# A change to a kernel

A Trainium2 kernel in Tile. Each change is traced through the code before it is run; then its result is given, and at the end why.

## The inputs

From the reference program:

~~~python
D_MODEL = 1024
BATCH = 1
SEQ = 256
DEPTH = 1
HEAD_DIM = 64
DA_HEADS = 8
DA_V_DIM = 2 * HEAD_DIM
NSA_HEADS = 16
NSA_GROUPS = 2
NSA_HPG = NSA_HEADS // NSA_GROUPS
CMP_BLOCK = 32
CMP_STRIDE = 16
CMP_HIDDEN = 256
SLC_BLOCK = 64
SLC_TOPN = 16
WIN = 512
Q_BLOCK = 128
SLC_Q_BLOCK = 64
D_FF = 2816
ROPE_THETA = 10000.0
EPS = 1e-6
NEG_INF = -1e30
FORCE_SCORE = 1e9
DA_QK_W = DA_HEADS * 2 * HEAD_DIM
DA_V_W = DA_HEADS * DA_V_DIM
NSA_Q_W = NSA_HEADS * HEAD_DIM
NSA_KV_W = NSA_GROUPS * HEAD_DIM
NSA_GATE_W = 3 * NSA_HEADS
IN_WIDTHS = (DA_QK_W, DA_QK_W, DA_V_W, NSA_Q_W) + (NSA_KV_W,) * 6 + (NSA_GATE_W, D_MODEL, D_MODEL)
D_IN = sum(IN_WIDTHS)
DEPTH_2 = 2
N_A_LAYERS = DEPTH_2 // 2
N_B_LAYERS = DEPTH_2 - N_A_LAYERS
CONV_WIDTH = 31
N_HEADS = 16
HEAD_DIM_2 = D_MODEL // N_HEADS
D_FF_2 = 4 * D_MODEL
D_PLE = 256
NEG_BIG = -1e30
_drawn_inputs = setup_inputs
def setup_inputs(seed=0):
    out = dict(first_inputs(seed))
    for name, value in second_inputs(seed + 1).items():
        if name != "x":
            out[name + "_2"] = value
    return out
def setup_inputs(seed=0):
    import zlib
    import numpy as np
    out = dict(_drawn_inputs(seed))
    spreads = {}
    factors = {'da_head_norm': 2.89,
     'cmp_pos': 3.552,
     'ffn2_norm': 3.022,
     'mix_norm_2': 3.41,
     'conv_b_pw1_2': 8.0,
     'conv_b_dw_2': 4.125,
     'conv_ln_g_2': 3.139,
     'conv_ln_b_2': 8.0,
     'conv_b_pw2_2': 2.698,
     'kv_norm_2': 5.931,
     'ple_norm_2': 8.0}
    for name, (base, spread) in spreads.items():
        noise = np.random.default_rng([zlib.crc32(name.encode()), seed]).standard_normal(out[name].shape)
        drawn = base * np.exp(spread * noise) if base else spread * noise
        out[name] = __import__('jax').numpy.asarray(drawn.astype(out[name].dtype))
    for name, factor in factors.items():
        out[name] = (out[name] * factor).astype(out[name].dtype)
    return out
~~~

## The kernel

This version passes the check below. Parts that the changes do not touch are left out, as marked.

~~~python
import math
from contextlib import ExitStack
import numpy as np
import concourse.bass as bass
import concourse.tile as tile
from concourse import mybir
F32 = mybir.dt.float32
F32R = mybir.dt.float32r
BF16 = mybir.dt.bfloat16
AF = mybir.ActivationFunctionType
ALU = mybir.AluOpType
AX = mybir.AxisListType
P = 128
T = 256
D = 1024
KD = D // P
DFF = 2816
KF = DFF // P
DFF2 = 4096
KF2 = DFF2 // P
HD = 64
EPS = 1e-6
NEG = -1e30
TAPS = 31
LAGS = 11
AHEAD = 2
WARM = 10
WIDE = 6
LATE = (1, 2)
LEAD = 1
EARLY = (2, 2)
KEEP = (16, 16)
LAG = (0, 1, 3)
SEQ = "x0 q0 x1 h0 h1 h2 h3 h4 q1 h5 q2 h6 v0 h7 q3 g c v1"
UNITS = "c0 n0 n1 d0 n2 n3 n4 d1 d2 n5 d3 n6 n7 n8 c1 n9 d4 n10 n11 d5 n12 n13 d6 n14 n15 d7"
PLAN = "p0 p1 q4 g2 p2 q5 p3 q6 g2 g2 q7 p4 g2 p5 p6 g2 g2 p7 g4"
FIRST = 0
SECOND = 12
W = (2, 1, 1)
GRP = 4
NB = 7
PRE = 4
PVN = (3, 5, 3, 1)
PREAT = (3, 4, 5, 6)
NCW = 3
REST = TAPS + 1 - 2 * LAGS
PIECE = {"conv": 8, "mix": 8, "att": 8}
CH = 8
NCH = 440
NRAW = 5
NHL = 4
NT = {"work": {"acc": 2, "sq": 2, "R": 3}, "mix": {"t": 6, "u": 2, "e": 2}, "all": {"t": 5, "u": 3, "th": 2, "e": 3}}
NBIG = 4
NA = 40
NM = {"mix": {"y": 16, "qk": 6}, "fox": {"y": 16}}
NH = 3
BANKS = {"mm": 2, "s": 2, "pt": 2, "at": 2}
CYCLE = {"mix": ["mm", "at"], "fox": ["mm", "at", "s"], "foxh": ["mm"], "foxv": ["s"], "foxp": ["mm", "at"], "conv": ["mm", "at", "s"], "ffn": ["mm", "at", "s"], "end": ["mm", "at"], "wo": ["mm", "at", "s"], "att": ["mm"], "wnsa": ["mm", "mm", "at", "at"], "wout": ["mm", "at"], "pw2": ["mm", "at", "s"]}
ATT = "at"
NP1, NP0, NPTH = 4, 3, 7
NS = "AADD"
FOX = "f0 x0 v1 f1 p0 p1 p2 p3 p4 p5 p6 p7 e1"
FXLEAD = 2
FSECOND = 12
FFIRST = 8
FLAG = (0, 1)
NKH = 4
KC = "DA"
FW = (2.25, 0.5, 1.5)
FS = "DD"
LAM_INIT = 0.8 - 0.6 * math.exp(-0.3 * 0)
COLS = [
# ... lines 73 to 75 left out
COLW = KD * len(COLS)
def rope_perm():
    m = np.arange(HD)
    return ((m % 32) // 16) * 32 + (m // 32) * 16 + m % 16
def shape_consts():
# ... lines 81 to 90 left out
    causal = np.where(q[None, :] <= q[:, None], f(0), f(NEG))
    ident = np.eye(P, dtype=f)
    n = np.arange(16)
    cm = np.zeros((P, 2, 16), f)
# ... lines 95 to 99 left out
    return np.concatenate(
        [cosT, sinT, causal, ident, cm.reshape(P, 32), cm01.reshape(P, 32)], axis=1
    ).astype(f)
CONSTW = 2 * T + 2 * P + 64
class Kern:
    def __init__(self, ctx, tc, ap):
        self.tc, self.nc, self.ap = tc, tc.nc, ap
        pool = lambda name, bufs, **k: ctx.enter_context(tc.tile_pool(name=name, bufs=bufs, **k))
        self.cp = pool("consts", 1)
        self.rawp = pool("raw", NRAW)
        self.hip = pool("hi", NHL)
        self.lop = pool("lo", NHL)
        self.actp = pool("act", NA)
        self.wk = pool("work", 2)
# ... lines 114 to 121 left out
    def nm(self, s="t"):
        self.n += 1
        return f"{s}{self.n}"
    def a(self, dt=F32):
        return self.actp.tile([P, T], dt, tag="a", name=self.nm("a"))
    def w(self, shape, tag, bufs=2, dt=F32):
        return self.wk.tile(shape, dt, tag=tag, bufs=bufs, name=self.nm(tag))
    def phase(self, name):
        if self.ph is not None:
            self.ph.close()
        if name == "ffn0":
            self.taps.close()
        self.ph = ExitStack()
        self.cycle = CYCLE.get(name, CYCLE["ffn"])
        self.stage = name
        self.name = name
        self.pp = self.ph.enter_context(self.tc.tile_pool(name=name, bufs=2, reuse_waits="pool"))
        if name == "f2w2":
            self.taps = ExitStack()
            self.tp = self.taps.enter_context(self.tc.tile_pool(name="taps", bufs=1, side="right"))
    def p(self, shape, tag, bufs, dt=F32):
        return self.pp.tile(shape, dt, tag=tag, bufs=bufs, name=self.nm(tag))
    def m(self, tag, dt=F32):
        return self.p([P, T], tag, NM[self.name][tag], dt)
    def h(self, dt=F32):
        return self.p([P, T], "h", NH, dt)
    def t(self, tag):
        n = NT.get(self.name, NT["all"])
        if tag in n:
            return self.p([P, T], tag, n[tag])
        return self.wk.tile([P, T], F32, tag=tag, bufs=NT["work"][tag], name=self.nm(tag))
    def big(self, dt=F32):
        return self.p([P, 512], "big", NBIG, dt)
    def bank(self, tag="mm"):
        if tag == "mm":
            self.turn += 1
            tag = self.cycle[self.turn % len(self.cycle)]
        return self.ps.tile([P, 512], F32, tag=tag, bufs=BANKS[tag], name=self.nm(tag))
    def weight(self, name, k, c0, width):
        need = math.ceil(width / P)
        if self.used + need > CH:
            self.next_chunk()
        u = self.used
        self.blocks.append((self.chunk, u * P, name, k, c0, width))
        self.used += need
        s = slice(u * P, u * P + width)
        return self.hi[:, s], self.lo[:, s]
    def next_chunk(self):
        if not self.ready:
            self.prefetch()
        self.used = 0
        self.chunk, self.hi, self.lo = self.ready.pop(0)
    def raw_chunk(self):
        self.loaded += 1
        raw = self.rawp.tile([P, CH * P], F32, tag="raw", name=self.nm("raw"))
        self.nc.sync.dma_start(raw, self.ap["wts"][self.loaded])
        return self.loaded, raw
    def raw_weight(self, c, u, name, k, width):
        self.blocks.append((c[0], u * P, name, k, 0, width))
        return c[1][:, u * P : u * P + width]
    def prefetch(self, two=False):
# ... lines 183 to 185 left out
        raw = self.rawp.tile([P, CH * P], F32, tag="raw", name=self.nm("raw"))
# ... lines 187 to 191 left out
        hi = self.hip.tile([P, CH * P], F32R, tag="hi", name=self.nm("hi"))
        lo = self.lop.tile([P, CH * P], F32R, tag="lo", name=self.nm("lo"))
        piece = PIECE.get(self.stage, 4)
        h = piece * P
        def high(i):
            s = slice(i * h, (i + 1) * h)
            nc.scalar.activation(hi[:, s], raw[:, s], AF.Copy)
        def low(i):
            s = slice(i * h, (i + 1) * h)
            nc.vector.tensor_tensor(lo[:, s], raw[:, s], hi[:, s].bitcast(F32), op=ALU.subtract)
        self.ready.append((chunk, hi, lo))
        n = CH // piece
        if two:
# ... lines 205 to 210 left out
    def mm3(self, out, pairs, first=True, last=True):
        nc = self.nc
        n = len(pairs)
        for i, ((sh, sl), (mh, ml)) in enumerate(pairs):
            nc.tensor.matmul(out, sh, mh, start=(first and i == 0), stop=False)
            nc.tensor.matmul(out, sh, ml, start=False, stop=False)
            nc.tensor.matmul(out, sl, mh, start=False, stop=(last and i == n - 1))
    def dense(self, name, c0, X, width=P):
        b = self.bank()
        out = b[:width, :T]
        self.mm3(out, [(self.weight(name, k, c0, width), X[k]) for k in range(len(X))])
        return out
    def dense_steps(self, name, c0, X, done):
        out = self.bank()[:, :T]
        for k in range(len(X)):
            self.mm3(out, [(self.weight(name, k, c0, P), X[k])], k == 0, k == len(X) - 1)
            if k == len(X) - 1:
                done(out)
            yield
    def early_steps(self, name, n, X, outs):
        out = outs[n] = self.bank()[:, :T]
        for k in range(KD):
            while len(X) <= k:
                yield False
            self.mm3(out, [(self.weight(name, k, n * P, P), X[k])], k == 0, k == KD - 1)
            yield
    def fill(self, n):
        while n > 0 and self.line:
            try:
                if next(self.line[0][1]) is False:
                    return
                n -= 1
                self.left -= 1
            except StopIteration:
                self.line.pop(0)
    def finish(self, key):
        while any(k == key for k, _ in self.line):
            if self.line[0][0] == key:
                for _ in self.line[0][1]:
                    self.left -= 1
                self.line.pop(0)
            else:
                self.fill(1)
    def put(self, key, steps, n):
        self.line.append((key, steps))
        self.left += n
    def pipeline(self, units, start, second, lag, w, keep):
        gens = [start(units[0])]
        self.fill(second)
        n = len(units)
        points = 3 * (n + lag[-1])
        def fill(weight):
            nonlocal points
            last = points <= 3 * (lag[-1] + 1)
            left = self.left - (0 if last else keep)
            self.fill(round(weight * left / max(points - (0 if last else 3 * (lag[-1] + 1)), 1)))
            points -= 1
        for i in range(n + lag[-1]):
# ... lines 269 to 277 left out
            fill(w[2])
    def split(self, src, scale=1.0, hi=None, lo=None, m=None):
        nc = self.nc
        if m:
            hi, lo = self.m(m, F32R), self.m(m, F32R)
        hi = self.a(F32R) if hi is None else hi
        lo = self.a(F32R) if lo is None else lo
        if isinstance(scale, float) and scale == 1.0:
            nc.scalar.activation(hi, src, AF.Copy)
            nc.vector.tensor_tensor(lo, src, hi.bitcast(F32), op=ALU.subtract)
        else:
            nc.scalar.mul(hi, src, scale)
            nc.vector.scalar_tensor_tensor(
                lo, src, scale, hi.bitcast(F32), op0=ALU.mult, op1=ALU.subtract
            )
        return hi, lo
    def col(self, name, k):
        i = COLS.index(name) * KD + k
        return self.cols[:, i : i + 1]
    def square_into(self, acc, x, last=False):
        nc = self.nc
        if not acc:
            acc = [self.t("acc")]
            nc.scalar.activation(acc[0], x, AF.Square)
        else:
            sq = self.t("sq")
            nc.scalar.activation(sq, x, AF.Square)
            if last:
                return [acc[0], sq]
            nc.vector.tensor_tensor(acc[0], acc[0], sq, op=ALU.add)
        return acc
    def col_sums(self, parts, tag="pt", b=None):
        b = self.bank(tag) if b is None else b
        for t in range(2):
            for i, p in enumerate(parts):
                self.ins = self.nc.tensor.matmul(
                    b[:, t : t + 1], p[:, t * P : (t + 1) * P], self.ones[:, 0:1],
                    start=(i == 0), stop=(i == len(parts) - 1),
                )
        return b[:, 0:2]
    def rsqrt(self, v, n):
        y = self.w([P, 16], "rs_y", 3)[:, :n]
        self.nc.gpsimd.tensor_tensor(y, v, self.mhalf[:, :n], op=ALU.pow)
        return y
    def mean_eps(self, s, n, count):
        v = self.w([P, 16], "rs_v", 3)[:, :n]
        self.nc.vector.tensor_scalar(v, s, 1.0 / count, EPS, op0=ALU.mult, op1=ALU.add)
        return v
    def broadcast(self, rcol, copy=True):
        nc = self.nc
        b = self.bank("pt")
        for t in range(2):
            d = self.w([P, P], "diag", 4)
            nc.vector.tensor_scalar(d, self.ident, rcol[:, t : t + 1], None, op0=ALU.mult)
            self.ins = nc.tensor.matmul(b[:, t * P : (t + 1) * P], self.ones, d, start=True, stop=True)
        if not copy:
            return b[:, :T]
        R = self.t("R")
        nc.vector.tensor_copy(R, b[:, :T])
        return R
    def stats(self, acc):
        r = self.rsqrt(self.mean_eps(self.col_sums(acc), 2, D), 2)
        return r, self.broadcast(r)
    def setup(self):
        nc, ap = self.nc, self.ap
        self.phase("w2")
        self.cols = self.cp.tile([P, COLW], F32, name="cols")
        nc.sync.dma_start(self.cols, ap["cols"])
        x0 = [self.p([P, 2, T], "x0", 4) for _ in range(4)]
        for k in range(4):
            nc.sync.dma_start(x0[k], ap["xT"][:, 2 * k : 2 * k + 2])
            if k == 0:
                self.next_chunk()
        self.x = [x0[k // 2][:, k % 2] for k in range(KD)]
        self.mhalf = self.cp.tile([P, 16], F32, name="mhalf")
        nc.vector.memset(self.mhalf, -0.5)
        nc.scalar.activation(self.w([P, 16], "warm", 1), self.mhalf, AF.Tanh)
        self.cst = self.cp.tile([P, CONSTW], F32, name="cst")
        for _ in range(AHEAD):
            self.prefetch()
        nc.sync.dma_start(self.cst, ap["cst"])
        self.cos = self.cst[:, 0:T]
        self.sin = self.cst[:, T : 2 * T]
        o = 2 * T
        self.ident = self.cst[:, o + P : o + 2 * P]
        self.cm = self.cst[:, o + 2 * P : o + 2 * P + 32].rearrange("p (t n) -> p t n", t=2)
        self.cm01 = self.cst[:, o + 2 * P + 32 : o + 2 * P + 64].rearrange("p (t n) -> p t n", t=2)
        self.ones = self.cp.tile([P, P], F32, name="ones")
        nc.vector.memset(self.ones, 1.0)
        b = self.bank("pt")[:, :P]
        for i in range(WARM):
            nc.tensor.matmul(b, self.ones, self.ones, start=(i == 0), stop=(i == WARM - 1))
        self.identb = self.cp.tile([P, P], BF16, name="identb")
        nc.vector.tensor_copy(self.identb, self.ident)
        self.maskb = self.cp.tile([P, P], BF16, name="maskb")
        nc.vector.tensor_copy(self.maskb, self.cst[:, o : o + P])
        self.maskb2 = self.cp.tile([P, 2, P], BF16, name="maskb2")
        for i in range(2):
            nc.vector.tensor_copy(self.maskb2[:, i], self.maskb)
    def feed(self, x, gains, acc, last):
        parts = [self.split(x, g) for g in gains]
        return self.square_into(acc, x, last), parts
    def tap_matrices(self):
        nc = self.nc
        self.dwm = {}
        todo = [(n, g) for n in range(KD) for g in range(2)][2 * KD - NB :]
        tab = self.tp.tile([P, NB, LAGS, 2], F32, name="dwt")
        nc.gpsimd.dma_start(tab, self.ap["dwt"])
        mask = self.tp.tile([P, HD], F32, name="dmask")
        def start():
            nc.vector.tensor_tensor(mask, self.ident[:, :HD], self.ident[:, HD:], op=ALU.add)
        def one(i, key):
            w = self.tp.tile([P, LAGS, P], F32, tag="dw", bufs=NB, name=self.nm("dw"))
            m = bass.AP(tensor=mask.tensor, offset=mask.offset, ap=[list(mask.ap[0]), [0, 2 * LAGS], [1, HD]])
            t = tab[:, i].rearrange("p l r -> p (l r)")
            nc.vector.tensor_tensor(
                w.rearrange("p l (r c) -> p (l r) c", r=2), m, self.bc(t, 2, HD), op=ALU.mult
            )
            self.dwm[key] = w
        return [start] + [lambda i=i, key=key: one(i, key) for i, key in enumerate(todo)]
    def swiglu(self, w1, w3, w2, X, R, after):
        nc = self.nc
        if w2 != "w2":
            self.phase(w2)
        H = []
        steps = self.tap_matrices() if w2 == "f2w2" else []
        for j in range(KF):
            b1, b3 = self.bank(), self.bank()
            o1, o3 = b1[:, :T], b3[:, :T]
            self.mm3(o1, [(self.weight(w1, k, j * P, P), X[k]) for k in range(KD)])
            self.mm3(o3, [(self.weight(w3, k, j * P, P), X[k]) for k in range(KD)])
            u = self.t("u")
            nc.vector.tensor_tensor(u, o1, R, op=ALU.mult)
            th = self.t("th")
            nc.scalar.activation(th, u, AF.Tanh, scale=0.5)
            nc.vector.scalar_tensor_tensor(u, th, 1.0, u, op0=ALU.add, op1=ALU.mult)
            h = self.t("t")
            ins = nc.vector.tensor_tensor(h, u, o3, op=ALU.mult)
            if steps and j >= 2:
                with self.tc.issue_after(ins.ins):
                    steps.pop(0)()
            H.append(self.split(h, 1.0, self.p([P, T], "H", 2 * KF, F32R), self.p([P, T], "H", 2 * KF, F32R)))
        Rq = self.t("R")
        nc.vector.tensor_scalar(Rq, R, 0.25, None, op0=ALU.mult)
        for n in range(KD):
            o = self.dense(w2, n * P, H)
            t = self.t("e")
            nc.vector.tensor_tensor(t, o, Rq, op=ALU.mult)
            x = self.a()
            nc.vector.tensor_tensor(x, t, self.x[n], op=ALU.add)
            self.x[n] = x
            after(n, x)
    def normed(self, gains):
        st = {"acc": None, "X": [[] for _ in gains]}
        def after(n, x):
            st["acc"], s = self.feed(x, [self.col(g, n) for g in gains], st["acc"], n == KD - 1)
            for i, v in enumerate(s):
                st["X"][i].append(v)
        return after, st
    def mix(self, X, rc, R, after):
# ... lines 438 to 442 left out
        RC = self.p([P, T], "RC", 1)
        RS = self.p([P, T], "RS", 1)
        nc.vector.scalar_tensor_tensor(RC, R, 0.125, self.cos, op0=ALU.mult, op1=ALU.mult)
        nc.vector.scalar_tensor_tensor(RS, R, 0.125, self.sin, op0=ALU.mult, op1=ALU.mult)
        shuf = list(range(16, 32)) + list(range(16))
        def rope(src, C, S):
            c = self.t("t")
            nc.vector.tensor_tensor(c, src, C, op=ALU.mult)
            s = self.t("t")
            nc.vector.stream_shuffle(s, src, shuf)
            nc.vector.tensor_tensor(s, s, S, op=ALU.mult)
            return c, s
        KH, KL = [], []
        V = self.p([P, 2, 4, HD], "VS", 1)
        G = self.p([P, 2, 48], "G", 1)
        def KV():
# ... lines 459 to 461 left out
            for b in range(2):
# ... lines 463 to 465 left out
                for g in range(2):
                    r = slice(g * HD, (g + 1) * HD)
                    for half in (g, 1 - g):
                        d = slice(half * HD, (half + 1) * HD)
                        nc.scalar.activation(KH[g][d, b], c[r], AF.Copy)
                        nc.vector.tensor_tensor(KL[g][d, b], c[r], KH[g][r, b].bitcast(F32), op=ALU.subtract)
            wv = [self.weight("vsvwg", k, 0, 2 * P + 48) for k in range(4)]
            bks = [self.bank() for _ in range(2)]
# ... lines 474 to 521 left out
        def hidden(r):
            if r == 0:
                self.hid = self.bank("s")[:, :P]
            c = self.raw_chunk()
            for i in (2 * r, 2 * r + 1):
                w = [self.raw_weight(c, 4 * (i % 2) + 2 * kv, f"cw1_{kv}", i, T) for kv in range(2)]
                for q in range(4):
                    nc.tensor.matmul(
                        self.hid[q * 32 : q * 32 + 32], Xc[q // 2][:, i], w[q // 2][:, q % 2 * P : q % 2 * P + P],
                        start=(i == 0), stop=(i == 15),
                    )
        def gelu():
            x = self.h()[:, :P]
            nc.scalar.activation(x, self.hid, AF.Copy)
            x2 = self.h()[:, :P]
            nc.vector.tensor_tensor(x2, x, x, op=ALU.mult)
            nc.vector.tensor_scalar(x2, x2, 0.044715, 1.0, op0=ALU.mult, op1=ALU.add)
            nc.vector.tensor_tensor(x2, x2, x, op=ALU.mult)
            nc.scalar.activation(x2, x2, AF.Tanh, scale=math.sqrt(2.0 / math.pi))
            nc.vector.scalar_tensor_tensor(x, x2, 1.0, x, op0=ALU.add, op1=ALU.mult)
            return x
        def compress_out(ge):
            tb = self.bank("pt")
            nc.tensor.transpose(tb[:, :P], ge, self.ident)
            tb = tb[:, :P].rearrange("p (v k n) -> p v k n", v=2, k=2)
            hT = self.w([P, 2, 30], "hT", 1)
            nc.vector.tensor_copy(hT, tb[:, 0, :, :30])
            for k in range(2):
                for g in range(2):
                    nc.scalar.activation(hTr[:, k, g, :, :15], self.bc(tb[:, 1, k, g * 15 : g * 15 + 15], 1, 4), AF.Copy)
            b = self.bank(ATT)
            for k in range(2):
# ... lines 554 to 572 left out
        def q_proj(j):
            def done(o):
                raw = self.a()
                nc.scalar.activation(raw, o, AF.Copy)
                c, s = rope(raw, self.cos, self.sin)
                nc.vector.tensor_tensor(c, c, s, op=ALU.add)
                q = self.p([P, 2, T], "QS", 8, F32R)
                for i in range(2):
                    r, d = slice(i * HD, (i + 1) * HD), slice((1 - i) * HD, (2 - i) * HD)
                    nc.scalar.activation(q[r, i], c[r], AF.Copy)
                    nc.vector.tensor_tensor(q[d, i], c[r], q[r, i].bitcast(F32), op=ALU.subtract)
                Qraw.append(raw)
                Qrope.append(q)
            yield from self.dense_steps("qns", j * P, X, done)
        def run(steps):
            for _ in steps:
                pass
        Vd = [self.a() for _ in range(8)]
        def v_proj(name, dest, X, rc, half):
            yield from self.v_steps(name, X, half, bks := [])
            for t in range(2):
                for i in range(2):
                    nc.scalar.mul(dest[half * 4 + t * 2 + i], bks[t][:, i * T : (i + 1) * T], rc[:, t : t + 1])
        KV()
        for step in SEQ.split():
            kind, n = step[0], int(step[1:] or 0)
            if kind == "x":
# ... lines 600 to 611 left out
        def cmp_unit(g):
            Pcs = []
            for t in range(2):
# ... lines 615 to 624 left out
                sb3 = sb[:, :P].rearrange("p (h n) -> p h n", h=8)
                nc.vector.tensor_tensor(sc, sb3, self.bc(self.cm[:, t], 1, 8), op=ALU.add)
                mx = self.w([P, 8], "mx", 2)
                nc.vector.tensor_reduce(mx, sc, axis=AX.X, op=ALU.max)
                nc.vector.tensor_tensor(sc, sc, self.bc(mx, 2, 16), op=ALU.subtract)
                nc.scalar.activation(sc, sc, AF.Exp, scale=rc[:, t : t + 1])
                dn = self.w([P, 8], "dn", 2)
# ... lines 632 to 634 left out
                nc.vector.tensor_tensor(dn, dn, g0, op=ALU.mult)
                nc.vector.tensor_tensor(sc, sc, self.bc(dn, 2, 16), op=ALU.mult)
                nc.vector.tensor_tensor(
                    Pc[:, :, :15], sc[:, :, :15], self.bc(self.cm01[:, t, :15], 1, 8), op=ALU.mult
# ... lines 639 to 653 left out
        Y = []
        def nsa_scores(h):
            j, half, g = h // 2, h % 2, h // 8
            E = []
# ... lines 658 to 684 left out
        def nsa_unit(h):
# ... lines 686 to 688 left out
            PT = [self.transposed3((p1[:, i, :P], p1[:, i, P:], p0[:, i])) for i in range(2)]
# ... lines 690 to 723 left out
            def query(o):
                raw = self.t("e")
                nc.scalar.activation(raw, o, AF.Copy)
                c, s = rope(raw, self.cos, self.sin)
                q = self.m("qk")
                nc.vector.tensor_tensor(q, c, s, op=ALU.add)
                Qd.append(q)
            def key(o):
                c, s = rope(o, RC, RS)
                k = self.m("qk")
                nc.vector.tensor_tensor(k, c, s, op=ALU.add)
                Kd.append(k)
            yield from self.dense_steps("qda", h * P, X, query)
            yield from self.dense_steps("kda", h * P, X, key)
        def v_at(dest, t, c0, w):
            half, c = divmod(c0, 512)
            i, c = divmod(c, T)
            return dest[half * 4 + t * 2 + i][:, c : c + w]
        O = []
# ... lines 743 to 745 left out
        def da_unit(h):
# ... lines 747 to 755 left out
            AT = self.transposed(p1)
# ... lines 757 to 785 left out
        TA, TB = [], []
        def gate(name, n):
            def done(o):
                u = self.t("u")
                nc.vector.tensor_tensor(u, o, R, op=ALU.mult)
                if name == "ga":
                    self.gt = self.p([P, 2, T], "QS", 8)
                t = self.gt[:, 0 if name == "ga" else 1]
                nc.scalar.activation(t, u, AF.Tanh, scale=0.5)
                (TA if name == "ga" else TB).append(t)
            yield from self.dense_steps(name, n * P, X, done)
        self.stage = "att"
        self.cycle = CYCLE["att"]
        self.line, self.left = [], 0
        pending = [("ga", j) for j in range(KD)]
        units = [(u[0], int(u[1:])) for u in UNITS.split()]
        NEED = {}
# ... lines 803 to 827 left out
        def start(u):
            kind, n = u
            for j in range(KD):
                if ("q", j) in NEED.get(u, ()):
                    self.finish(("q", j))
                if ("d", j) in NEED.get(u, ()):
                    self.finish(("d", j))
            if kind == "d" and n % 4 == 0 and any(k == ("v", n // 4) for k, _ in self.line):
                self.finish(("v", n // 4))
            g = {"n": nsa_unit, "d": da_unit, "c": cmp_unit}[kind](n)
            next(g)
            return g
# ... lines 840 to 846 left out
        YD = [self.split(o) for o in O]
        M = []
# ... lines 849 to 867 left out
    def v_steps(self, name, X, half, bks):
        nc = self.nc
        bks.extend(self.bank() for _ in range(2))
        for k in range(KD):
            wk = self.weight(name, k, half * 512, 512)
            for t in range(2):
# ... lines 874 to 878 left out
                if (k, t) != (KD - 1, 1):
                    yield
    def bc(self, v, axis, n):
        ap = [list(e) for e in v.ap]
        ap.insert(axis, [0, n])
        return bass.AP(tensor=v.tensor, offset=v.offset, ap=ap)
    def scores(self, sets):
# ... lines 886 to 898 left out
        return banks
    def softmax(self, b, rcol):
        nc = self.nc
        m3 = self.w([P, 3], "m3", 4)
# ... lines 903 to 913 left out
        pt = self.p([P, 4 * P], "P1", NP1)[:, : 3 * P]
# ... lines 915 to 924 left out
    def transposed3(self, A):
        nc = self.nc
        tb = self.bank("pt")
        for o, a in enumerate((A[2], A[0], A[1])):
            nc.tensor.transpose(tb[:, o * P : (o + 1) * P], a, self.ident)
        pt = self.p([P, 3 * P], "PTh", NPTH)
        nc.scalar.activation(pt, tb[:, : 3 * P], AF.Copy)
        return pt
    def transposed(self, A):
        return self.transposed3([A[:, i * P : (i + 1) * P] for i in range(3)])
    def residual(self, o, n, after):
        x = self.a()
        self.nc.vector.tensor_tensor(x, o, self.x[n], op=ALU.add)
        self.x[n] = x
        after(n, x)
    def ple_loads(self, i):
        X = []
        for k in range(2):
            t = self.t("e")
            self.nc.scalar.dma_start(t, self.ap["pT"][i * 2 + k])
            X.append(t)
        return X
    def ple_value(self, i, n, X):
        o = self.dense(f"pp_{i}", n * P, X)
        t = self.a()
        self.nc.scalar.mul(t, o, 0.5)
        return t
    def ffn(self, i, X, R, after):
        nc = self.nc
        self.phase(f"ffn{i}")
        H = []
# ... lines 956 to 963 left out
        nc.vector.tensor_tensor(R2, R, R, op=ALU.mult)
# ... lines 965 to 969 left out
    def ple(self, i, X, R, pv, after):
        nc = self.nc
        self.stage = f"ple{i}"
        for n in range(KD):
            o = self.dense(f"pg_{i}", n * P, X)
            u = self.t("u")
            nc.vector.tensor_tensor(u, o, R, op=ALU.mult)
            nc.scalar.activation(u, u, AF.Tanh, scale=0.5)
            t = self.t("th")
            nc.vector.scalar_tensor_tensor(t, u, 1.0, pv[n], op0=ALU.add, op1=ALU.mult)
            self.residual(t, n, after)
    def conv(self, X, R, after):
# ... lines 982 to 998 left out
        U = []
        acc = acc2 = None
# ... lines 1001 to 1050 left out
        def stats(n, v, back):
            nonlocal acc, acc2
            nc.vector.tensor_tensor(v, v, back, op=ALU.add)
            if n == 0:
                b = self.bank("pt")
                nc.tensor.matmul(b[:, :T], nmean, v, start=True, stop=True)
                self.shift = self.p([P, T], "cm0", 1)
                nc.vector.tensor_copy(self.shift, b[:, :T])
                v0 = v
                v = self.a()
                nc.vector.tensor_tensor(v, v0, self.shift, op=ALU.add)
                acc = self.t("acc")
                nc.vector.tensor_copy(acc, v)
            else:
                if n < KD - 1:
                    nc.vector.tensor_tensor(acc, acc, v, op=ALU.add)
            acc2 = self.square_into(acc2, v, n == KD - 1)
            U.append(v)
# ... lines 1069 to 1080 left out
        XP = [self.split(t) for t in self.ple_loads(0)]
# ... lines 1082 to 1084 left out
        def value():
            pv.append(self.ple_value(0, len(pv), XP))
        ys, lasts = [], [None, None]
        def centre(n):
            nc.vector.tensor_tensor(U[n], U[n], ML, op=ALU.subtract)
        def act(n):
            v = U[n]
            nc.vector.tensor_tensor(v, v, RL, op=ALU.mult)
            t = self.t("t")
            nc.scalar.activation(t, v, AF.Tanh, scale=gh[:, n : n + 1], bias=bh[:, n : n + 1])
            y = self.p([P, T], "cy", 4)
            if n < 2:
                nc.vector.tensor_scalar(y, v, self.col("ln_g", n), self.col("ln_b", n), op0=ALU.mult, op1=ALU.add)
            else:
                nc.scalar.activation(y, v, AF.Identity, scale=self.col("ln_g", n), bias=self.col("ln_b", n))
            ts.append(t)
            ys.append(y)
        def gated(n):
            y = ys[n]
            nc.vector.scalar_tensor_tensor(y, ts[n], 1.0, y, op0=ALU.add, op1=ALU.mult)
            S.append((self.a(F32R), self.a(F32R)))
            lasts[0] = nc.scalar.activation(S[n][0], y, AF.Copy)
        def rest(n):
            lasts[1] = nc.vector.tensor_tensor(S[n][1], ys[n], S[n][0].bitcast(F32), op=ALU.subtract)
        while len(pv) < PVN[0]:
            value()
        engines = {mybir.EngineType.DVE, mybir.EngineType.Activation}
        with self.tc.manual_schedule(engines=engines):
            b = self.bank("pt")
            s1 = self.col_sums([acc, U[-1]], b=b)
            s2 = self.col_sums(acc2, b=b[:, 2:])
            with self.tc.issue_after(self.ins.ins):
                while len(pv) < PVN[1]:
                    value()
            mu = self.w([P, 2], "r1", 1)
            nc.vector.tensor_scalar(mu, s1, 1.0 / D, None, op0=ALU.mult)
            m2 = self.w([P, 2], "r2", 1)
            nc.vector.tensor_tensor(m2, mu, mu, op=ALU.mult)
            v = self.mean_eps(s2, 2, D)
            nc.vector.tensor_tensor(v, v, m2, op=ALU.subtract)
            r = self.rsqrt(v, 2)
            ML = self.broadcast(mu, False)
            with self.tc.issue_after(self.ins.ins):
                while len(pv) < PVN[2]:
                    value()
            RL = self.broadcast(r, False)
# ... lines 1131 to 1134 left out
            for n in range(KD + LATE[1]):
# ... lines 1136 to 1139 left out
                if n == PVN[3]:
                    with self.tc.issue_after(rl.ins):
                        while len(pv) < KD:
                            value()
                if 0 <= n - LATE[0] < KD:
# ... lines 1145 to 1152 left out
        def done(n, o):
            t = self.t("e")
            nc.scalar.activation(t, o, AF.Identity, bias=self.col("pw2_b", n), scale=0.5)
            self.residual(t, n, after)
        outs = [self.bank()[:, :T] for _ in range(WIDE)]
        with self.tc.issue_after(lasts[0].ins), self.tc.issue_after(lasts[1].ins):
            for k in range(KD):
                for n, o in enumerate(outs):
                    self.mm3(o, [(self.weight("pw2", k, n * P, P), S[k])], k == 0, k == KD - 1)
            for n in range(KD):
                done(n, outs[n] if n < WIDE else self.dense("pw2", n * P, S))
        return pv
    def fox(self, Xk, rc, R, after):
# ... lines 1166 to 1174 left out
        nc.vector.tensor_scalar(tri, self.maskb, 0.0, None, op0=ALU.is_lt)
        nc.vector.tensor_tensor(tri, tri, self.ident, op=ALU.add)
        KB = [self.p([P, 2, T], "kb", NKH, F32R) for _ in range(NKH)]
        QB = [self.p([P, 2, T], "qb", NKH, F32R) for _ in range(NKH)]
        for k in KB:
            nc.gpsimd.memset(k.bitcast(F32), 0.0)
        sel = self.p([P, 16], "sel", 1)
        nc.vector.tensor_tensor(sel, self.ident[:, 0:16], self.ident[:, 32:48], op=ALU.add)
        for i in (64, 96):
            nc.vector.tensor_tensor(sel, sel, self.ident[:, i : i + 16], op=ALU.add)
        o = self.dense("wf", 0, Xk, 16)
        lg = self.t("t")[:16]
# ... lines 1187 to 1189 left out
        def log_gates():
            tb = self.bank("pt")
            for t in range(2):
                nc.tensor.transpose(tb[:, t * 16 : t * 16 + 16], lg[:, t * P : (t + 1) * P], self.ident[:16, :16])
            for t in range(2):
                c = slice(t * 16, t * 16 + 16)
# ... lines 1196 to 1209 left out
        def gate_sums():
            c = self.bank("pt")[:16, :T]
            nc.tensor.matmul(c[:, :P], z[:, 0:16], tri, start=True, stop=True)
            nc.tensor.matmul(c[:, P:], z[:, 0:16], self.ones, start=True, stop=False)
            nc.tensor.matmul(c[:, P:], z[:, 16:32], tri, start=False, stop=True)
            cs = self.p([P, 2, T], "fcs", 1, F32R)[:16]
            self.split(c, -1.0, cs[:, 0], cs[:, 1])
            for k in KB:
                for i in range(2):
# ... lines 1219 to 1224 left out
        def forget(i):
            (gate_sums if i else log_gates)()
            yield
        Vf = self.p([P, 2, D], "VS", 1)
        def v_half(half):
            yield from self.v_steps("wv", Xk, half, bks := [])
            for t in range(2):
                nc.scalar.mul(Vf[:, t, half * 512 : half * 512 + 512], bks[t], rc[:, t : t + 1])
        Q, K = [], []
        Y = []
        def proj(j):
            def key(o):
# ... lines 1237 to 1240 left out
                for i in range(2):
# ... lines 1242 to 1245 left out
                    else:
                        nc.scalar.activation(kh[d, i], k[r], AF.Copy)
                    nc.vector.tensor_tensor(kb[r, i], k[r], kh[r, i].bitcast(F32), op=ALU.subtract)
                K.append((kh, kb))
            def query(o):
                q = self.t("t")
                nc.vector.scalar_tensor_tensor(q, o, 0.125, R, op0=ALU.mult, op1=ALU.mult)
                qs = self.p([P, 2, T], "qs", NKH, F32R)
                qb = QB[j % NKH]
                for i in range(2):
                    r, d = slice(i * HD, (i + 1) * HD), slice((1 - i) * HD, (2 - i) * HD)
                    nc.scalar.activation(qs[r, i], q[r], AF.Copy)
                    nc.vector.tensor_tensor(qs[d, i], q[r], qs[r, i].bitcast(F32), op=ALU.subtract)
                    nc.gpsimd.tensor_copy(qb[r, i], q[r])
                    nc.gpsimd.tensor_copy(qb[d, i], self.bc(sel[d, 2 * j + i], 1, T))
                Q.append((qs, qb))
            yield from self.dense_steps("wk", j * P, Xk, key)
            yield from self.dense_steps("wq", j * P, Xq, query)
        def head(h):
# ... lines 1265 to 1274 left out
            PT = self.transposed(pt)
# ... lines 1276 to 1278 left out
            if i == 1:
                o = self.bank(ATT)[:, :T]
                for kt in range(2):
                    for e, p in enumerate((self.even, PT)):
                        nc.tensor.matmul(
                            o[e * HD : (e + 1) * HD, kt * P :],
# ... lines 1285 to 1287 left out
                        )
                Y.append(self.split(o, m="y"))
            yield
        pv = []
        def values(i):
            X = [self.split(t) for t in loads]
            for n in range(KD):
                pv.append(self.ple_value(i, n, X))
                yield
        Xq = []
        self.cycle = CYCLE["foxv"]
        for _ in v_half(0):
            pass
        def queries(_):
            for n in range(KD):
                Xq.append(self.split(self.x[n], self.col("mix1", n)))
                yield
        loads = self.ple_loads(1)
        self.line, self.left = [], 0
        for what in FOX.split():
            kind, j = what[0], int(what[1:])
            steps = {"f": forget, "p": proj, "v": v_half, "e": values, "x": queries}[kind](j)
# ... lines 1310 to 1312 left out
            self.put(("w", n), self.early_steps("wo", n, Y, early), KD)
        def start(h):
            self.finish(("p", min(h + FXLEAD, 15) // 2))
            if h == 8:
                self.finish(("v", 1))
            g = head(h)
            next(g)
            return g
        self.cycle = CYCLE["foxp"]
        with self.tc.manual_schedule(engines={mybir.EngineType.PE}):
            self.fill(FFIRST)
            self.cycle = CYCLE["foxh"]
            self.pipeline(list(range(16)), start, FSECOND, FLAG, FW, KEEP[1])
            self.fill(1000)
        self.stage = "wo"
        self.cycle = CYCLE["wo"]
        for n in range(KD):
            o = early[n] if n in early else self.dense("wo", n * P, Y)
            self.residual(o, n, after)
        return pv
    def run(self, out):
        nc = self.nc
        self.setup()
        st = {"X": [[self.split(self.x[n], self.col("ffn1_norm", n)) for n in range(KD)]], "acc": None}
        for n in range(KD):
            st["acc"] = self.square_into(st["acc"], self.x[n])
        _, R = self.stats(st["acc"])
        nxt, st2 = self.normed(["mix_norm"])
        self.swiglu("w1", "w3", "w2", st["X"][0], R, nxt)
        rc, R = self.stats(st2["acc"])
        nxt, st = self.normed(["ffn2_norm"])
        self.mix(st2["X"][0], rc, R, nxt)
        _, R = self.stats(st["acc"])
        f = {"acc": None, "acc2": None, "X": [], "xg": []}
        def after(n, x):
            f["acc"] = self.square_into(f["acc"], x, n == KD - 1)
            xg = self.a()
            nc.scalar.mul(xg, x, self.col("final_norm", n))
            f["acc2"] = self.square_into(f["acc2"], xg, n == KD - 1)
            f["X"].append(self.split(xg, self.col("mix0", n)))
            f["xg"].append(xg)
        self.swiglu("f2w1", "f2w3", "f2w2", st["X"][0], R, after)
        s1, s2 = self.col_sums(f["acc"]), self.col_sums(f["acc2"])
        r1 = self.w([P, 2], "r1", 1)
        nc.vector.tensor_copy(r1, self.rsqrt(self.mean_eps(s1, 2, D), 2))
        v = self.w([P, 2], "r2", 1)
        nc.vector.tensor_tensor(v, r1, s2, op=ALU.mult)
        nc.vector.tensor_tensor(v, v, r1, op=ALU.mult)
        r2 = self.rsqrt(self.mean_eps(v, 2, D), 2)
        rr = self.w([P, 2], "rr", 1)
        nc.vector.tensor_tensor(rr, r1, r2, op=ALU.mult)
        R = self.broadcast(rr)
        R1 = self.broadcast(r1)
        for n in range(KD):
            h = f["xg"][n]
            nc.vector.tensor_tensor(h, h, R1, op=ALU.mult)
            self.x[n] = h
        nxt, st = self.normed(["ffn0"])
        pv = self.conv(f["X"], R, nxt)
        _, R = self.stats(st["acc"])
        nxt, st2 = self.normed(["ple0"])
        self.ffn(0, st["X"][0], R, nxt)
        _, R = self.stats(st2["acc"])
        nxt, st = self.normed(["kv_norm"])
        self.ple(0, st2["X"][0], R, pv, nxt)
        rc, R = self.stats(st["acc"])
        nxt, st2 = self.normed(["ffn1"])
        pv = self.fox(st["X"][0], rc, R, nxt)
        _, R = self.stats(st2["acc"])
        nxt, st = self.normed(["ple1"])
        self.ffn(1, st2["X"][0], R, nxt)
        _, R = self.stats(st["acc"])
        f = {"acc": None}
        self.cycle = CYCLE["end"]
        tb = [[self.bank(tag) for _ in range(2)] for tag in ("s", "pt")]
        def after(n, x):
            f["acc"] = self.square_into(f["acc"], x, n == KD - 1)
            xg = self.t("t")
            nc.scalar.mul(xg, x, self.col("final2", n))
            for t in range(2):
                o = tb[t][n // 4][:, (n % 4) * P : (n % 4 + 1) * P]
                nc.tensor.transpose(o, xg[:, t * P : (t + 1) * P], self.ident)
        self.ple(1, st["X"][0], R, pv, after)
        r = self.rsqrt(self.mean_eps(self.col_sums(f["acc"], "mm"), 2, D), 2)
        for t in range(2):
            for i in range(2):
                o = self.p([P, 512], "o", 4)
                if i:
                    nc.vector.tensor_scalar(o, tb[t][i], r[:, t : t + 1], None, op0=ALU.mult)
                else:
                    nc.scalar.mul(o, tb[t][i], r[:, t : t + 1])
                (nc.sync if i else nc.scalar).dma_start(out[t * P : (t + 1) * P, i * 512 : (i + 1) * 512], o)
        self.ph.close()
def tiles_of(a):
    return a.reshape(-1, P).T
def phased(w):
    d = np.zeros((KD, 2, 2, HD, LAGS, 2), np.float32)
    w = w.reshape(TAPS, KD, 2, HD)
    for lag in range(LAGS):
        for p in range(2):
            for r in range(2):
                i = TAPS - 1 - (2 * lag + r - p)
                if REST <= i < TAPS:
                    d[:, :, p, :, lag, r] = w[i]
    return d.reshape(2 * KD, P, LAGS, 2)
def blocks_of(d):
    m = np.zeros((len(d), 2, HD, LAGS, 2, HD), np.float32)
    c = np.arange(HD)
    m[:, :, c, :, :, c] = d.reshape(len(d), 2, HD, LAGS, 2).transpose(2, 0, 1, 3, 4)
    return m.reshape(len(d), P, LAGS, P)
def lay_out(inputs):
    g = {k: np.asarray(v) for k, v in inputs.items()}
# ... lines 1425 to 1439 left out
        pt = g["cmp_pos"][0, kv].reshape(16, 2, HD).transpose(2, 1, 0)
# ... lines 1441 to 1446 left out
    arrays = {
# ... lines 1448 to 1456 left out
        "dwb": np.tile(g["conv_b_dw_2"].reshape(KD, 2, HD).transpose(2, 0, 1), (2, 1, 1)),
# ... lines 1458 to 1462 left out
    widths = [1024, 1024, 1024, 1024] + [128] * 6 + [48, D, D]
    parts = np.split(win, np.cumsum(widths)[:-1], axis=1)
    qda, kda, vda, qns, kc, vc, ks, vs, kw, vw, gns, ga, gb = parts
    mats = {
        "w1": g["ffn1_w1"][0], "w3": g["ffn1_w3"][0], "w2": g["ffn1_w2"][0],
# ... lines 1468 to 1485 left out
def build(arrays):
    import concourse.bacc as bacc
    nc = bacc.Bacc("TRN2", target_bir_lowering=False, num_devices=1)
    ap = {
        k: nc.dram_tensor(f"in_{k}", list(v.shape), F32, kind="ExternalInput").ap() for k, v in arrays.items()
    }
    ap["wts"] = nc.dram_tensor("in_wts", [NCH, P, CH * P], F32, kind="ExternalInput").ap()
    out = nc.dram_tensor("out_0_dram", [T, D], F32, kind="ExternalOutput").ap()
    with tile.TileContext(nc, schedule_with_timeline_sim=True) as tc, ExitStack() as ctx:
        k = Kern(ctx, tc, ap)
        k.run(out)
    assert k.loaded < NCH, k.loaded
    return nc, k.blocks
def pack(blocks, mats):
    wts = np.zeros((NCH, P, CH * P), np.float32)
    for chunk, at, name, k, c0, width in blocks:
        wts[chunk, :, at : at + width] = mats[name][k * P : (k + 1) * P, c0 : c0 + width]
    return wts
def kernel(**inputs):
    from concourse.bass_utils import run_bass_kernel_spmd
    arrays, mats = lay_out(inputs)
    arrays = {k: np.ascontiguousarray(v) for k, v in arrays.items()}
    nc, blocks = build(arrays)
    feed = {f"in_{k}": v for k, v in arrays.items()}
    feed["in_wts"] = pack(blocks, mats)
    r = run_bass_kernel_spmd(nc, [feed], core_ids=[0])
    got = r.results[0]["out_0_dram"]
    return got.reshape(1, T, D)
~~~

## The check

Each version is built for the chip and then run in the instruction-level simulator with its race detector on. The run must end, and the outputs must be finite and agree with the reference within bounds. A version can fail by a data race, a semaphore race, a deadlock, NaN or inf, wrong values, a read of memory that it has not written, or a refusal by the build. The simulator fills memory that was never written with NaN and refuses most reads of bytes that still belong to an earlier tile. Tile gives a tile its slot at its first write; tiles of one tag take their slots in the order in which the code first writes them, while other ready work may be reordered; a deadlock over slots is found when the kernel is built. The race detector takes semaphore waits and drains, with what follows from them, as order. Queue order serves between TensorE's matmuls and transposes, except in the row-tile case below; on another engine it does not order a compute instruction's write after an earlier compute instruction's read, whatever the distance. It also counts as data races, when nothing orders them, two engines on one PSUM bank and 32-partition quadrant, reads included; two matmuls from different row tiles of one tiling mode into one bank and quadrant; and two Pool instructions in which different Q7 cores both read or both write the same 16 partitions, the cores being counted from each operand's start partition. A wait on an engine's compute instruction covers its earlier compute instructions. Most reads of SBUF or PSUM bytes last written under another tensor's name are refused, padding included.

## Change 1, to the kernel above

~~~diff
--- before.py
+++ after.py
@@ -335,9 +335,37 @@
         R = self.t("R")
         nc.vector.tensor_copy(R, b[:, :T])
         return R
+    def sums(self, parts):
+        nc = self.nc
+        s = parts[0]
+        if len(parts) > 1:
+            nc.vector.tensor_tensor(s, s, parts[1], op=ALU.add)
+        hi, lo = self.split(s, 1.0, *(self.w([P, T], "ms", 2, F32R) for _ in range(2)))
+        b = self.bank("pt")
+        for t in range(2):
+            for i, p in enumerate((hi, lo)):
+                nc.tensor.matmul(
+                    b[:, t : t + 1], p[:, t * P : (t + 1) * P], self.onesr[:, 0:1], start=(i == 0), stop=(i == 1)
+                )
+        return b[:, 0:2]
+    def spread(self, rcol):
+        nc = self.nc
+        r = self.w([P, 2, 2], "rhl", 2, F32R)
+        nc.vector.tensor_copy(r[:, 0], rcol)
+        nc.vector.tensor_tensor(r[:, 1], rcol, r[:, 0].bitcast(F32), op=ALU.subtract)
+        d = self.w([P, 4, P], "diag4", 1, F32R)
+        v = r.rearrange("p i t -> p (i t)").bitcast(F32)
+        nc.vector.tensor_tensor(d, self.bc(self.ident, 1, 4), self.bc(v, 2, P), op=ALU.mult)
+        d = d.rearrange("p i n -> p (i n)")
+        b = self.bank("pt")[:, :T]
+        for i in range(2):
+            nc.tensor.matmul(b, self.onesr, d[:, i * T : (i + 1) * T], start=(i == 0), stop=(i == 1))
+        R = self.t("R")
+        nc.vector.tensor_copy(R, b)
+        return R
     def stats(self, acc):
-        r = self.rsqrt(self.mean_eps(self.col_sums(acc), 2, D), 2)
-        return r, self.broadcast(r)
+        r = self.rsqrt(self.mean_eps(self.sums(acc), 2, D), 2)
+        return r, self.spread(r)
     def setup(self):
         nc, ap = self.nc, self.ap
         self.phase("w2")
@@ -364,6 +392,8 @@
         self.cm01 = self.cst[:, o + 2 * P + 32 : o + 2 * P + 64].rearrange("p (t n) -> p t n", t=2)
         self.ones = self.cp.tile([P, P], F32, name="ones")
         nc.vector.memset(self.ones, 1.0)
+        self.onesr = self.cp.tile([P, P], F32R, name="onesr")
+        nc.vector.tensor_copy(self.onesr, self.ones)
         b = self.bank("pt")[:, :P]
         for i in range(WARM):
             nc.tensor.matmul(b, self.ones, self.ones, start=(i == 0), stop=(i == WARM - 1))
@@ -1352,7 +1382,7 @@
             f["X"].append(self.split(xg, self.col("mix0", n)))
             f["xg"].append(xg)
         self.swiglu("f2w1", "f2w3", "f2w2", st["X"][0], R, after)
-        s1, s2 = self.col_sums(f["acc"]), self.col_sums(f["acc2"])
+        s1, s2 = self.sums(f["acc"]), self.sums(f["acc2"])
         r1 = self.w([P, 2], "r1", 1)
         nc.vector.tensor_copy(r1, self.rsqrt(self.mean_eps(s1, 2, D), 2))
         v = self.w([P, 2], "r2", 1)
@@ -1361,8 +1391,8 @@
         r2 = self.rsqrt(self.mean_eps(v, 2, D), 2)
         rr = self.w([P, 2], "rr", 1)
         nc.vector.tensor_tensor(rr, r1, r2, op=ALU.mult)
-        R = self.broadcast(rr)
-        R1 = self.broadcast(r1)
+        R = self.spread(rr)
+        R1 = self.spread(r1)
         for n in range(KD):
             h = f["xg"][n]
             nc.vector.tensor_tensor(h, h, R1, op=ALU.mult)
~~~

### Trace

**Step 1. The diff by hunk.**
- Hunk 1a adds `sums`: an in-place add into `parts[0]`, two `[P, T]` F32R tiles of new tag "ms" (bufs 2, pool `work`), one "pt" bank, and four matmuls with a one-column moving operand.
- Hunk 1b adds `spread`: tag "rhl" `[P, 2, 2]` (bufs 2), tag "diag4" `[P, 4, P]` (bufs 1), one "pt" bank, two matmuls 256 columns wide, and one "R" tile.
- Hunk 1c routes `stats` to both.
- Hunk 2 adds constant `onesr` `[P, P]` F32R.
- Hunks 3 and 4 replace `col_sums` and `broadcast` in `run`. The `conv` body still calls `col_sums` and `broadcast`, and the last phase still calls `col_sums`.

**Step 2. Does the in-place add destroy something?** `square_into(..., last=True)` returns `[acc[0], sq]`, and `sums` writes `s` into `acc[0]`. No printed line reads that tile after `stats`. The first `stats` receives a one-element list, since `last` is False there, so `len(parts) > 1` skips the add. For `f["acc"]` and `f["acc2"]` there are two "acc" and two "sq" tiles, and each call touches its own pair. Closed by `return [acc[0], sq]`.

**Step 3. The split and slots of "ms".** The call `self.split(s, 1.0, *(...))` gives hi and lo positionally. ScalarE writes hi first, then VectorE writes lo = s - hi. With two slots, call 2 takes hi's slot after the matmuls of call 1 that read it, and lo's likewise. Those matmuls depend only on call 1, so no cycle of slots arises. The release waits come from Tile.

**Step 4. PSUM in `sums`.** For t=0, columns 0:1 get hi with start, then lo with stop. For t=1, columns 1:2 get hi with start, then lo. The second start clears the bank's bits (the Trainium skill, PSUM page) after group t=0 is complete, and data stays. The sum is s^T times ones, so column t holds positions t*128 to t*128+127, as before.

**Step 5. `spread` values.** `r[:, 0]` is the rounded rcol and `r[:, 1]` the rest, both `[P, 2]`. Flattened, v = (hi0, hi1, lo0, lo1). `self.bc(self.ident, 1, 4)` is `[P, 4, P]` and `self.bc(v, 2, P)` is `[P, 4, P]`. After flattening, trip i=0 reads columns 0:256 (the hi diagonals for t=0, 1), and i=1 reads 256:512 (lo). Ones times diagonal gives R[·, t*128+q] = hi+lo. Each diagonal entry is an already rounded number times 1.0. The PSUM output is 256 fp32 = 1 KiB in one bank. Values hold.

**Step 6. `onesr` and order.** `nc.vector.tensor_copy(self.onesr, self.ones)` follows the memset of `ones` in `setup`, before any `stats`. It is written whole under its own name. `ident` arrives by the `cst` DMA before any `spread`. Closed.

**Step 7. Is a one-column F32R moving operand legal?** The unchanged printed F32R matmuls have even moving widths, such as T=256. The former `col_sums` used plain F32 for width 1. The Trainium skill does not say whether float32r accepts an odd or single column count. This stays open and is not used as the deciding fact.

**Step 8. Space in the heaviest printed phase.** During `f2w2` the swiglu pool, the "taps" pool and all permanent pools are alive. Bytes per partition:
- raw 5×4096 = 20480; hi 4×4096 = 16384; lo 16384; act 40×1024 = 40960. Sum 94208.
- Phase pool: "H" 44×1024 = 45056; t, u, th, e = (5+3+2+3)×1024 = 13312. Sum 58368, running 152576.
- Taps: "dw" 7×11×128×4 = 39424; `dwt` 7×22×4 = 616, padded 640; `dmask` 256. Sum 40320, running 192896.
- Constants: `cst` 832×4 = 3328; `ones` 512; `identb` 256; `maskb` 256; `maskb2` 512; `mhalf` 64. Sum 4928, running 197824.
- `cols`: at least the 15 names printed in calls, 15×8×4 = 480, running 198304.
- Work pool large tags: acc 2048, sq 2048, R 3072, "diag" 2048. Sum 9216, running 207520.
- Work pool small tags: rs_y 192, rs_v 192, warm 64, r1, r2, rr 96 padded, hT 256, m3 128, mx 64, dn 64. Sum 1056, running 208576.

The usable size is 224 - 16, about 208 KiB or about 212,800 bytes (the Trainium skill, SBUF page). Before the change, at most 4416 bytes remain, less whatever the left-out lines put in `work` or `consts`.

**Step 9. What the change adds.** "ms" 2×1024 = 2048; "diag4" 4×128×4 = 2048; `onesr` 512; "rhl" 2×16 bytes, padded 2×32 = 64. Sum 4672. The new total is 213248, which is about 400 bytes over.

**Step 10. Does padding carry the result?** Unpadded, the small tags come to 888 instead of 1056, `dwt` 616 instead of 640, and "rhl" 32 instead of 64. That saves 224 and gives 213024, still about 200 over. Left-out lines can only add to it: `cmp_unit`'s `sc` is 8×16 fp32 (512 bytes), though its pool is not visible.

**Step 11. Is any old tag freed?** "diag" looks replaced, but `ML = self.broadcast(mu, False)` and `RL = self.broadcast(r, False)` in `conv` keep all four buffers. `work` and `consts` are entered on `ctx` for the whole kernel, so their new tags lie beside "H" and "dw". The taps pool opens in `phase("f2w2")` beside the phase pool and closes only at "ffn0". Nothing shrinks.

**Step 12. The constant NB=7.** One more "dw" buffer would cost 5632 bytes plus its table share, more than what is left. This agrees with a kernel already filled close to the limit, so the count matches the passing version.

**Step 13. Weighing.** Arithmetic, order, PSUM groups and slots close. The space sum at `f2w2` exceeds 208 KiB by a small margin from printed tags alone, and the one-column F32R matmul is a second, unproven ground for a refusal by the build. Both would be met before any simulation. The margin is thin and depends on the exact usable size, so some chance of passing remains. The forecast is that the build finds no space.

Verdict before the run: the build refuses it (chance of passing: 23 in 100).

### Result

The version was refused by the build.

~~~text
ValueError: Not enough space for pool "taps" with 39.375 kb per partition, max_allocated=0 in MemoryType.SB. There was 35.625 kb per partition left
  Pool allocated at kernel.py:141
  line 1538, in kernel: nc, blocks = build(arrays)
  line 1524, in build: with tile.TileContext(nc, schedule_with_timeline_sim=True) as tc, ExitStack() as ctx:
~~~

## Trying a fix

Steps 8, 9 and 11 found this fault: "taps" needs 39.375 kb and finds 35.625, so 3.75 kb are missing beside the 4672 bytes of "ms", "diag4", `onesr` and "rhl". The repair places the new operands in existing slots, leaving every pool at its old size.

~~~diff
--- before.py
+++ after.py
@@ -341,5 +341,5 @@
         if len(parts) > 1:
             nc.vector.tensor_tensor(s, s, parts[1], op=ALU.add)
-        hi, lo = self.split(s, 1.0, *(self.w([P, T], "ms", 2, F32R) for _ in range(2)))
+        hi, lo = self.split(s)
         b = self.bank("pt")
         for t in range(2):
@@ -351,14 +351,16 @@
     def spread(self, rcol):
         nc = self.nc
-        r = self.w([P, 2, 2], "rhl", 2, F32R)
-        nc.vector.tensor_copy(r[:, 0], rcol)
-        nc.vector.tensor_tensor(r[:, 1], rcol, r[:, 0].bitcast(F32), op=ALU.subtract)
-        d = self.w([P, 4, P], "diag4", 1, F32R)
-        v = r.rearrange("p i t -> p (i t)").bitcast(F32)
-        nc.vector.tensor_tensor(d, self.bc(self.ident, 1, 4), self.bc(v, 2, P), op=ALU.mult)
-        d = d.rearrange("p i n -> p (i n)")
+        r = self.w([P, 16], "rs_v", 3, F32R)[:, :4]
+        nc.vector.tensor_copy(r[:, :2], rcol)
+        nc.vector.tensor_tensor(r[:, 2:4], rcol, r[:, :2].bitcast(F32), op=ALU.subtract)
+        v = r.bitcast(F32)
         b = self.bank("pt")[:, :T]
         for i in range(2):
-            nc.tensor.matmul(b, self.onesr, d[:, i * T : (i + 1) * T], start=(i == 0), stop=(i == 1))
+            d = self.a(F32R)
+            nc.vector.tensor_tensor(
+                d.rearrange("p (t n) -> p t n", t=2), self.bc(self.ident, 1, 2),
+                self.bc(v[:, 2 * i : 2 * i + 2], 2, P), op=ALU.mult
+            )
+            nc.tensor.matmul(b, self.onesr, d, start=(i == 0), stop=(i == 1))
         R = self.t("R")
         nc.vector.tensor_copy(R, b)
@@ -391,8 +393,9 @@
         self.cm = self.cst[:, o + 2 * P : o + 2 * P + 32].rearrange("p (t n) -> p t n", t=2)
         self.cm01 = self.cst[:, o + 2 * P + 32 : o + 2 * P + 64].rearrange("p (t n) -> p t n", t=2)
-        self.ones = self.cp.tile([P, P], F32, name="ones")
-        nc.vector.memset(self.ones, 1.0)
+        ones = self.a()[:, :P]
+        nc.vector.memset(ones, 1.0)
         self.onesr = self.cp.tile([P, P], F32R, name="onesr")
-        nc.vector.tensor_copy(self.onesr, self.ones)
+        nc.vector.tensor_copy(self.onesr, ones)
+        self.ones = self.onesr.bitcast(F32)
         b = self.bank("pt")[:, :P]
         for i in range(WARM):
~~~

The split and both diagonals fit "a" slots, the four scalars fit "rs_v", and one constant serves both dtypes, so no pool grows. At the printed `stats` calls about 32 of 40 "a" slots hold live values, so the short-lived tiles should close no cycle of slots. The main remaining risk is the one-column F32R moving operand of step 7, which the refusal over space may have hidden; it keeps the chance near even. Chance of passing: 52 in 100.

The patched version was refused by the build.

~~~text
DOES NOT COMPILE: (Matmult: I-202)Source Kernel "build:"File "kernel.py",line 347 [INTERNAL_ERROR] [NCC_IXCG864] ISA check failed
 6# 0x000055C31E3E059B in bin/walrus_driver
[cut]
~~~

### A second try, on top of the first

The first patch cured the space fault: the pools are placed and the build reaches code generation. Another fault that the first one hid now shows. The message, cut at its end, reports "ISA check failed" for Matmult I-202 at line 347. Counted from the hunk header, line 347 is the matmul of `sums`. Its operands `p` and `self.onesr[:, 0:1]` are F32R and its output `b[:, t : t + 1]` is one column wide; the old `col_sums` used F32 at that width, and every other printed F32R matmul is even and wider. The message does not name the rule, so an even width is the likely demand. The repair streams two equal ones columns into columns 2t and 2t+1, an even start, and returns one of each pair, so the sums stay in F32R.

~~~diff
--- before.py
+++ after.py
@@ -346,7 +346,7 @@
             for i, p in enumerate((hi, lo)):
                 nc.tensor.matmul(
-                    b[:, t : t + 1], p[:, t * P : (t + 1) * P], self.onesr[:, 0:1], start=(i == 0), stop=(i == 1)
+                    b[:, 2 * t : 2 * t + 2], p[:, t * P : (t + 1) * P], self.onesr[:, 0:2], start=(i == 0), stop=(i == 1)
                 )
-        return b[:, 0:2]
+        return b[:, 0:4].rearrange("p (t c) -> p t c", c=2)[:, :, 0]
     def spread(self, rcol):
         nc = self.nc
~~~

Each pair of columns holds the same sum, and the returned view takes columns 0 and 2, so `mean_eps` and the product with `s2` see the old values. Both groups stay whole and in sequence within one bank. The F32R matmuls of `spread` are 256 wide like other accepted ones. What remains is whether two columns satisfy the check, the strided view, and the first simulation of the borrowed slots. Chance of passing: 80 in 100.

The patched version passed the check.

The run confirms both repairs together; the patched version was not run on a chip. The patch cures both faults for the check. The first try's count of "a" slots was loose: by the printed lines, about 32 are live at some `stats` calls and fewer at others, 16 at the first. It gives up the single four-block multiply in `spread` for two and computes each sum twice. Sharing `onesr` and "rs_v" was not shown to be needed: at "taps", `onesr` and "rhl" would take 576 of about 832 spare bytes. That two columns satisfy the ISA check is now shown; the exact rule is not.

## Why change 1 failed

Two rules decide the case. From the language: every tag of a live pool reserves its `bufs` slots, and the pools open together must fit in a partition. Before the change `work` and `consts` were smaller, which left room for "taps".

From the runs: the build's ISA check refuses the F32R matmul whose moving operand and output are one column wide, and accepts the same matmul with two. Before the change `col_sums` streamed its one column as plain F32, so no F32R matmul of `stats` had that width. Code generation comes after the pools are placed, so the shortage hid this refusal.

On a chip. The build refuses this version, so no program exists and nothing reaches a chip.

The trace in hindsight. The forecast was right. Steps 8, 9 and 11 decided it. The first message does not show the growth or the tags that are not freed; these follow from the code, and they fit the shortage and the patched version, which places its pools.

The printed tags undercount: against about 212,800 usable bytes the trace's total is about 400 over, while the message shows 3840, so about 3,400 bytes lie outside its sum. Step 8's "at most 4416 bytes remain" was a ceiling; the message implies about 832. Step 10 rightly said that left-out lines can only add.

Step 7 left the one-column F32R operand open, and step 13 named it as a second ground for a refusal by the build. The first try settled it: with enough space, that matmul was refused. It was a fault in its own right, and the version would have failed even with the space.

To carry over. When a change adds tags to a pool that lives for the whole kernel, add their bytes times `bufs` to the phase where the open pools together take the most bytes, and check that any tag supposedly replaced has no remaining caller. When it also moves a matmul from F32 to F32R, look for a width that no accepted F32R matmul has, such as a single column.
